# A change to a kernel

A Trainium2 kernel in raw Bass. Each change is traced through the code before it is run; then its result is given, and at the end why.

## The inputs

From the reference program:

~~~python
D_MODEL = 1024
BATCH = 1
SEQ = 256
DEPTH = 2
DEC_BATCH = 8
DEC_SEQ = 1
PAST_LEN = 2048
PAGE_SIZE = 128
D_CONV = D_MODEL
CONV_W = 3
N_HEADS = 4
D_MLSTM = 2 * D_MODEL
DV = D_MLSTM // N_HEADS
DK = DV // 2
D_QK = N_HEADS * DK
CHUNK = 64
D_FF = 2816
EPS = 1e-6
IN_SIZES = (D_CONV, D_CONV, D_CONV, D_QK, D_QK, D_MLSTM, D_MLSTM, N_HEADS, N_HEADS, D_MODEL, D_MODEL)
IN_COLS = 3 * D_CONV + 2 * D_QK + 2 * D_MLSTM + 2 * N_HEADS + 2 * D_MODEL
kernel_name = 'gated_conv_mlstm_macaron_step'
_drawn_inputs = setup_inputs
def setup_inputs(seed: int = 0) -> dict:
    key = jax.random.key(seed)
    ks = jax.random.split(key, 24)
    nrm = lambda k, shp, s: jax.random.normal(k, shp, jnp.float32) * s
    gain = lambda k, shp: 1.0 + 0.05 * jax.random.normal(k, shp, jnp.float32)
    return {
        'x_prompt': nrm(ks[0], (BATCH, SEQ, D_MODEL), 1.0),
        'x_sample': nrm(ks[1], (DEC_BATCH, DEC_SEQ, D_MODEL), 1.0),
        'state_conv': nrm(ks[2], (DEPTH, DEC_BATCH, CONV_W - 1, D_CONV), 1.0),
        'state_mlstm_c': nrm(ks[3], (DEPTH, DEC_BATCH, N_HEADS, DK, DV), 1.0),
        'state_mlstm_n': nrm(ks[4], (DEPTH, DEC_BATCH, N_HEADS, DK), 1.0),
        'state_mlstm_m': nrm(ks[5], (DEPTH, DEC_BATCH, N_HEADS), 1.0),
        'g_ffn1': gain(ks[6], (DEPTH, D_MODEL)),
        'w_ffn1_gu': nrm(ks[7], (DEPTH, D_MODEL, 2 * D_FF), D_MODEL ** -0.5),
        'w_ffn1_down': nrm(ks[8], (DEPTH, D_FF, D_MODEL), D_FF ** -0.5),
        'g_mix': gain(ks[9], (DEPTH, D_MODEL)),
        'w_in': nrm(ks[10], (DEPTH, D_MODEL, IN_COLS), D_MODEL ** -0.5),
        'w_conv': nrm(ks[11], (DEPTH, CONV_W, D_CONV), CONV_W ** -0.5),
        'b_igate': nrm(ks[12], (DEPTH, N_HEADS), 0.1),
        'b_fgate': jnp.linspace(3.0, 6.0, N_HEADS, dtype=jnp.float32) + nrm(ks[13], (DEPTH, N_HEADS), 0.1),
        'g_head': gain(ks[14], (DEPTH, D_MLSTM)),
        'w_proj_a': nrm(ks[15], (DEPTH, D_CONV, D_MODEL), D_CONV ** -0.5),
        'w_proj_b': nrm(ks[16], (DEPTH, D_MLSTM, D_MODEL), D_MLSTM ** -0.5),
        'w_out': nrm(ks[17], (DEPTH, D_MODEL, D_MODEL), D_MODEL ** -0.5),
        'g_ffn2': gain(ks[18], (DEPTH, D_MODEL)),
        'w_ffn2_gu': nrm(ks[19], (DEPTH, D_MODEL, 2 * D_FF), D_MODEL ** -0.5),
        'w_ffn2_down': nrm(ks[20], (DEPTH, D_FF, D_MODEL), D_FF ** -0.5),
        'g_final': gain(ks[21], (D_MODEL,)),
    }
def setup_inputs(seed=0):
    import zlib
    import numpy as np
    out = dict(_drawn_inputs(seed))
    spreads = {}
    factors = {'g_head': 2.923}
    for name, (base, spread) in spreads.items():
        noise = np.random.default_rng([zlib.crc32(name.encode()), seed]).standard_normal(out[name].shape)
        drawn = base * np.exp(spread * noise) if base else spread * noise
        out[name] = __import__('jax').numpy.asarray(drawn.astype(out[name].dtype))
    for name, factor in factors.items():
        out[name] = (out[name] * factor).astype(out[name].dtype)
    return out
~~~

## The kernel

This version passes the check below. Parts that the changes do not touch are left out, as marked.

~~~python
import concourse.bass as bass
from concourse import mybir
from contextlib import ExitStack
F32 = mybir.dt.float32
F32R = mybir.dt.float32r
ACT = mybir.ActivationFunctionType
ALU = mybir.AluOpType
P = 128
DEPTH = 2
D = 1024
NP, NS = 256, 8
T = NP + NS
H, DK, DV = 4, 256, 512
D_FF = 2816
EPS = 1e-6
KT = D // P
FT = D_FF // P
VT_TILES = H * DV // P
VPH = DV // P
KPH = DK // P
# ... lines 21 to 29 left out
FFN_CHUNKS = C_DOWN + DOWN_CHUNKS * DOWN_GROUPS
FFN_GROUPS = 2 * FFN_PAIRS + DOWN_GROUPS
UNIT_GROUPS = D // GW
C_IN = FFN_CHUNKS
C_PA = C_IN + 11 * UNIT_GROUPS * 2
# ... lines 35 to 47 left out
U_GB, U_GC, U_XA, U_Q, U_K, U_V, U_O = 0, 1, 2, 3, 4, 5, 7
# ... lines 49 to 55 stand in the diff
                  y_prompt, y_sample, conv_p, c_p, n_p, m_p, conv_s, c_s, n_s, m_s):
    with ExitStack() as ctx:
        def sb(name, shape, dt=F32):
            return ctx.enter_context(nc.sbuf_tensor(name, shape, dt))
        def sem(name):
            return ctx.enter_context(nc.semaphore(name))
        X = sb("residual", [P, KT, T])
# ... lines 63 to 68 left out
        QK = sb("q_k", [P, 2 * KT, T])
        GA, GM = QK[:, 0:KT, :], QK[:, KT:2 * KT, :]
        VH = sb("v_heads", [P, VT_TILES, T])
# ... lines 72 to 78 stand in the diff
        act_tmp = sb("act_tmp", [P, 2, T])
        val = sb("value_tmp", [P, 2, T])
        val2 = sb("value_tmp2", [P, 2, T])
        sq = sb("squares", [P, 2, T])
        sq_sum = sb("square_sums", [P, 2, T])
        rstd = sb("rstd", [P, T])
        stage = sb("stage", [P, 2, DV])
        ident = sb("identity", [P, P])
        ones = sb("ones", [P, P])
        causal = sb("causal_limit", [P, NP])
        eps = sb("eps", [P, 1])
# ... lines 90 to 92 left out
        bias_f = sb("bias_f", [H, DEPTH])
        wg = sb("gate_weights", [P, KT, 2 * H])
# ... lines 95 to 101 stand in the diff
        n_old = sb("n_old", [NS * H, DK])
        small = sb("small_transposed", [P, SM_END])
# ... lines 104 to 108 left out
        r_den = sb("sample_reciprocal", [P, H, NS])
        gate_s = sb("sample_gate", [P, VT_TILES, NS])
# ... lines 111 to 120 stand in the diff
        h_sq = val2[:, 1, 0:P].rearrange("p (h v b) -> p h v b", h=H, v=VPH)
# ... lines 122 to 128 left out
        gate_mx = U[0:H, 7, 0:NP]
# ... lines 130 to 136 stand in the diff
        x_rows = VH[:, 0:8, :].rearrange("p a t -> p (a t)")[:, 0:2 * D].rearrange("p (s d) -> p s d", s=2)
        xs_rows = VH[0:NS, 8:12, :].rearrange("p a t -> p (a t)")[:, 0:D]
# ... lines 139 to 141 left out
        ps = ctx.enter_context(nc.psum_tensor("psum", [P, 8, 512], F32))
        pair = [ps[:, 0:2, 0:T], ps[:, 2:4, 0:T]]
        V_BANK, S_BANK, T_BANK = 4, 5, 6
# ... lines 145 to 153 stand in the diff
        chunk_done = sem("chunk_done")
# ... lines 155 to 179 left out
        tr_done = sem("tokens_transposed")
        tr_free = [sem("tr_bank0_free"), sem("tr_bank1_free")]
# ... lines 182 to 186 left out
        score_done = sem("score_done")
        decay_arg = sem("decay_arg")
        decay_ready = sem("decay_ready")
# ... lines 190 to 200 stand in the diff
        np_copied = sem("n_prompt_copied")
        npt_done = sem("n_prompt_transposed")
# ... lines 203 to 210 stand in the diff
        num_done = sem("sample_num_done")
        hs_sum_ready = sem("sample_sum_ready")
# ... lines 213 to 218 left out
        stored = sem("stored")
# ... lines 220 to 225 stand in the diff
        block = ctx.enter_context(nc.Block())
# ... lines 227 to 250 left out
            def unit(l, c0, col):
                for j in range(8):
                    load(l, c0 + j, j % SLOTS, to(j % SLOTS), rows_of(w_in, l, CK * (j % 2), CK, col + GW * (j // 2)))
# ... lines 254 to 275 left out
        def _(pool):
# ... lines 277 to 288 left out
            with pool.Fori(0, DEPTH) as l:
# ... lines 290 to 304 stand in the diff
        def dve_split(dve, l, c, slot):
# ... lines 306 to 308 left out
# ... lines 309 to 314 stand in the diff
                act.wait_ge(chunk_done, 1 + l * CHUNKS + c)
                act_split(act, l, c + AHEAD, (j + AHEAD) % SLOTS)
# ... lines 317 to 367 left out
            with act.Fori(0, DEPTH) as l:
                def l1(c=0):
                    return l + (1 + c)
# ... lines 371 to 385 left out
                for part, w0 in enumerate((0, 32)):
                    ins = act.activation(wg_h[:, 0:KT * 36].rearrange("p (k c) -> p k c", c=36)[:, :, w0:w0 + H],
# ... lines 388 to 391 left out
                act.wait_ge(gate_exp_in, l1())
                act.activation(gate_ex, gate_na, ACT.Exp)
                act.drain()
# ... lines 395 to 400 stand in the diff
                def unit(c0, evac, sample=lambda g, s: None, last=lambda g: None):
                    for g in range(4):
                        for j in range(2):
                            sample(g, j)
                            ahead(l, c0 + 2 * g + j, 2 * g + j)
                        wait_group(l, c0 + 2 * g + 2)
                        evac(g)
                        last(g)
                with act.Fori(0, 2) as i:
                    unit(i * 8 + C_IN, lambda g: act.activation(
                        QK[:, bass.ds(i * 8 + 2 * g, 2), :], pair[g % 2], ACT.Copy).then_inc(pair_free[g % 2], 1))
                act.wait_ge(small_copied, l1())
# ... lines 413 to 436 stand in the diff
                    act.activation(v_rows[0:NS, (t - 12) * 512:(t - 11) * 512], ps[0:NS, T_BANK + t % 2, :],
# ... lines 438 to 480 stand in the diff
                act.wait_ge(npt_copied, l1())
                act.dma_start(n_p[bass.ds(l, 1), 0].rearrange("a h (kt p) -> (a h kt) p", p=P), np_row).then_inc(n_stored, 16)
                act.wait_ge(tail_copied, l1())
                act.dma_start(conv_p[bass.ds(l, 1), 0].rearrange("a r d -> (a r) d"),
                              stage[0:2, :, :].rearrange("p a b -> p (a b)")).then_inc(stage_stored[0], 16)
                act.dma_start(conv_s[bass.ds(l, 1), :, 1, :].rearrange("a b d -> (a b) d"),
                              stage[2:2 + NS, :, :].rearrange("p a b -> p (a b)")).then_inc(stage_stored[1], 16)
                def gate_evac(dst):
                    def evac(g):
                        act.activation(dst(g), pair[g % 2], ACT.Sigmoid).then_inc(pair_free[g % 2], 1)
                    return evac
                act.wait_ge(n_stored, 1 + l * (16 * (H + 1)) + 16 * (H + 1))
                with act.Fori(0, 2) as i:
# ... lines 494 to 505 stand in the diff
# ... lines 506 to 521 left out
            act.wait_ge(small_loaded, DEPTH * 16 * SMALL_LOADS)
            act.wait_ge(m_stored, 1 + DEPTH * 16 * 2)
# ... lines 524 to 531 stand in the diff
            norm_n = [0]
            def ahead(l, c, j):
                dve_split(dve, l, c + AHEAD, (j + AHEAD) % SLOTS)
# ... lines 535 to 599 left out
            with dve.Fori(0, DEPTH) as l:
                def l1(c=0):
                    return l + (1 + c)
# ... lines 603 to 640 left out
                def unit(c0, evac, sample=lambda g, s: None, last=lambda g: None):
                    for g in range(4):
                        for j in range(2):
                            sample(g, j)
                            ahead(l, c0 + 2 * g + j, 2 * g + j)
                        if evac:
                            wait_group(l, c0 + 2 * g + 2)
                            evac(g)
                        last(g)
# ... lines 650 to 670 left out
                def sample_state(n, s, b, h):
                    dve.wait_ge(c_scaled, l * (NS * H) + (n + 1))
                    dve.wait_ge(vbc_done, l * (NS * H) + (n + 1))
                    for kt in range(KPH):
# ... lines 675 to 686 stand in the diff
                    TT(v_rows[32:32 + NS, cols], ps[0:NS, T_BANK + t % 2, :], v_rows[0:NS, cols].bitcast(F32),
                       ALU.subtract).then_inc(tr_free[t % 2], 1)
                def head_decay(h):
                    dve.wait_ge(score_done, l * H + (h + 1))
                    STT(decay[:, 0:NP], ps[:, T_BANK + 1, 0:NP], aw_t[:, 0, 0, h:h + 1], causal[:, :], ALU.add, ALU.min)
                    STT(decay[:, NP:NP + P], ps[:, T_BANK + 1, P:NP], aw_t[:, 0, 1, h:h + 1], causal[:, 0:P],
                        ALU.add, ALU.min).then_inc(decay_arg, 1)
                    for st in range(2):
                        kk = k_tok[:, st, h * DK:(h + 1) * DK]
# ... lines 696 to 723 stand in the diff
                    TT(r_den[:, :, :], d, s_bc[:, :, 2, :], ALU.max)
# ... lines 725 to 727 left out
                    dve.reciprocal(r_den[:, :, :], r_den[:, :, :])
# ... lines 729 to 747 stand in the diff
                    dve.tensor_copy(u_keep[:, 2 * g:2 * g + 2, :], U[:, 2 * g:2 * g + 2, NP - 2:T])
                def gb_evac(g):
# ... lines 750 to 753 left out
                    for j in (1, 0):
                        dve.drain()
                        for f in range(2):
# ... lines 757 to 761 left out
                            STT(t, cv_t[:, k, :, j], w, t, ALU.mult, ALU.add)
# ... lines 763 to 782 stand in the diff
                        dve.wait_ge(pair_free[g % 2], 1 + l * (GROUPS // 2) + (i * 2 + (ORDER_G["o0"] // 2 + g // 2 + 1)))
# ... lines 784 to 789 left out
                        dve.tensor_copy(B_h[:, bass.ds(tile, 2), 0:NP], val[:, :, 0:NP])
# ... lines 791 to 799 stand in the diff
                dve.drain()
# ... lines 801 to 825 stand in the diff
                for v in range(VPH):
# ... lines 827 to 868 left out
        def _(pe):
# ... lines 870 to 920 left out
            with pe.Fori(0, DEPTH) as l:
                def l1(c=0):
                    return l + (1 + c)
# ... lines 924 to 935 left out
                def unit(c0, g0, before=lambda g, s: None, after=lambda g, s: None, end=lambda g: None):
                    for g in range(4):
                        for j in range(2):
                            before(g, j)
                            if j == 0:
                                group_free(l, g0 + g // 2, g % 2)
                            product(l, c0 + 2 * g + j, (2 * g + j) % SLOTS, CK, pair[g % 2], A_h, A_l, CK * j, j == 0, j == 1)
                            after(g, j)
                        end(g)
                with pe.Fori(0, 2) as i:
                    unit(i * 8 + C_IN, i * 2 + G_IN // 2)
# ... lines 947 to 953 stand in the diff
                for h in range(H):
                    at = SM_S + 24 * h
                    pe.matmul(ps[:, T_BANK, at:at + 24], ident[0:H, h:h + 1].broadcast_to([H, P]),
                              s_rows[:, :, :], start=True, stop=True)
                for kt in range(KPH):
                    at = SM_N + 32 * kt
# ... lines 960 to 980 left out
                def scores(h):
# ... lines 982 to 984 left out
                    else:
                        pe.wait_ge(av_read, l * H + h)
                    for st in range(2):
                        for kt in range(KPH):
# ... lines 989 to 1012 stand in the diff
                              v_rows[:, bass.ds(h * DV, DV)], start=True, stop=True).then_inc(vbc_done, 1)
                def numerator(n, s, b, h):
                    pe.wait_ge(c_new, 1 + l * (NS * H) + (n + 1))
                    for v in range(VPH):
                        for kt in range(KPH):
                            out = num_s[:, bass.ds(h, 1), v, b:b + 1].rearrange("p a c -> p (a c)")
                            q = q_s[:, bass.ds(h, 1), kt, b:b + 1].rearrange("p a c -> p (a c)")
                            ins = pe.matmul(out, C[s][:, kt, v * P:(v + 1) * P], q, start=kt == 0, stop=kt == KPH - 1)
                    ins.then_inc(num_done, 1)
                def sample_den():
                    pe.wait_ge(qn_ready, l1())
                    pe.matmul(den_s, ones[:, :], qn_sum[:, :, :], start=True, stop=True)
# ... lines 1025 to 1033 stand in the diff
                            pe.wait_ge(pair_free[p], 1 + l * (GROUPS // 2) + ORDER_G["gc"] // 2)
                    if i < 4:
                        for t in range(4 * i, 4 * i + 4):
                            tokens(t)
# ... lines 1038 to 1044 stand in the diff
                        scores((i - 3) // 2)
# ... lines 1046 to 1081 stand in the diff
                own_step(pe)
# ... lines 1083 to 1127 left out
~~~

## The check

Each version is built for the chip and then run in the instruction-level simulator with its race detector on. The run must end, and the outputs must be finite and agree with the reference within bounds. A version can fail by a data race, a semaphore race, a deadlock, NaN or inf, wrong values, a read of memory that it has not written, or a refusal by the build. The simulator fills memory that was never written with NaN and refuses most reads of bytes that still belong to an earlier tile. The race detector takes semaphore waits and drains, with what follows from them, as order. Queue order serves between TensorE's matmuls and transposes, except in the row-tile case below; on another engine it does not order a compute instruction's write after an earlier compute instruction's read, whatever the distance. It also counts as data races, when nothing orders them, two engines on one PSUM bank and 32-partition quadrant, reads included; two matmuls from different row tiles of one tiling mode into one bank and quadrant; and two Pool instructions in which different Q7 cores both read or both write the same 16 partitions, the cores being counted from each operand's start partition. A wait on an engine's compute instruction covers its earlier compute instructions. Most reads of SBUF or PSUM bytes last written under another tensor's name are refused, padding included.

## Change 1, to the kernel above

~~~diff
--- before.py
+++ after.py
@@ -49,7 +49,7 @@
 ORDER_G = {name: G_IN + UNIT_GROUPS * n for n, name in enumerate(["q", "k", "v0", "v1", "gc", "xa", "gb", "o0", "o1", "ga", "gm"])}
 PAR_FFN1, PAR_MIX, PAR_FFN2, PAR_CONV, PAR_HEAD, PARS = 0, 8, 16, 24, 48, 64
 OP_NORM1, OP_NORM2, OP_YA, OP_MIX, OP_NORM3, OPS = 0, 8, 16, 24, 32, 40
-SM_AW, SM_S, SM_N, SM_CV, SM_END = 0, 16, 112, 176, 304
+SM_AW, SM_S, SM_N, SM_CV, SM_END = 0, 24, 120, 184, 312
 NORMS = 3
 def build_program(nc, x_prompt, x_sample, state_conv, state_c, state_n, state_m, g_ffn1, w_gu1, w_dn1,
                   g_mix, w_in, w_conv, b_i, b_f, g_head, w_pa, w_pb, w_out, g_ffn2, w_gu2, w_dn2, g_final,
@@ -72,7 +72,8 @@
         k_tok = sb("k_tokens", [P, 2, H * DK])
         v_tok = sb("v_tokens", [P, 2, H * DV])
         U = sb("conv_input", [P, KT, T])
-        C = [sb(f"c_state{i}", [P, KPH, DV]) for i in range(2)]
+        C = [sb(f"c_state{i}", [P, KPH, DV]) for i in range(2)] + \
+            [v_tok[:, i // 2, (i % 2) * KPH * DV:(i % 2 + 1) * KPH * DV].rearrange("p (a b) -> p a b", a=KPH) for i in range(4)]
         raw = [sb(f"raw_ring{i}", [P, CHUNK]) for i in range(SLOTS)]
         hi = [sb(f"hi_ring{i}", [P, CHUNK], F32R) for i in range(SLOTS)]
         lo = [sb(f"lo_ring{i}", [P, CHUNK], F32R) for i in range(SLOTS)]
@@ -95,7 +96,6 @@
         wg_h = sb("gate_weights_hi", [P, KT * 36 + P - 36], F32R)
         wg_l = sb("gate_weights_lo", [P, KT * 36 + P - 36], F32R)
         rows = sb("head_rows", [H, 2, NP])
-        aw = sb("a_w_rows", [H, 2, NP])
         s_rows = sb("sample_rows", [H, 3, NS])
         m_new = sb("m_new", [H, NS])
         m_old = sb("m_old", [H, NS])
@@ -111,10 +111,12 @@
         h_sum = sb("sample_square_sum", [P, H, NS])
         u_keep = sb("conv_tail", [P, KT, 2 + NS])
         np_col = sb("n_prompt_columns", [P, H * KPH])
+        head_den = sb("head_denominators", [P, 2, H])
+        head_ms = sb("head_square_columns", [P, 2, H])
+        head_f = sb("head_factors", [P, 2, H])
         decay = sq[:, :, :].rearrange("p a t -> p (a t)")[:, 0:NP + P]
         score = val2[:, :, :].rearrange("p a t -> p (a t)")[:, 0:NP + P]
-        exp_m = sq_sum[:, 0, 0:NP]
-        head_r = sq_sum[:, 1, 0:NP]
+        diag = [t[:, :, :].rearrange("p a t -> p (a t)")[:, 0:4 * P].rearrange("p (s t) -> p s t", s=4) for t in (sq_sum, sq)]
         n_out = act_tmp[0:NS * H, 0, 0:DK]
         np_row = act_tmp[0:H * KPH, 1, 0:P]
         h_s = val2[:, 0, 0:P].rearrange("p (h v b) -> p h v b", h=H, v=VPH)
@@ -130,7 +132,8 @@
         gate_i = sq[0:H, 0, :]
         s_inter = sq[0:H, 1, 0:NS]
         conv_rows = VH[0:2 * NS, 0:4, :].rearrange("p a t -> p (a t)")[:, 0:D]
-        aw_t = small[:, SM_AW:SM_S].rearrange("p (kind st h) -> p kind st h", kind=2, st=2)
+        aw = VH[0:H, 12:15, 0:NP]
+        aw_t = small[:, SM_AW:SM_S].rearrange("p (kind st h) -> p kind st h", kind=3, st=2)
         s_bc = small[:, SM_S:SM_N].rearrange("p (h kind b) -> p h kind b", h=H, kind=3)
         n_t = small[:, SM_N:SM_CV].rearrange("p (kt b h) -> p kt b h", kt=KPH, b=NS)
         cv_t = small[:, SM_CV:SM_END].rearrange("p (t b j) -> p t b j", t=KT, b=NS)
@@ -145,9 +148,10 @@
         num_s = ps[:, S_BANK, 0:P].rearrange("p (h v b) -> p h v b", h=H, v=VPH)
         den_s = ps[:, S_BANK, P:P + H * NS]
         n_rows_ps = ps[0:NS * H, S_BANK, 256:512]
-        den_p = ps[:, S_BANK, 256:512]
-        np_ps = ps[:, S_BANK, 160:160 + H * KPH]
-        npt_ps = ps[0:H * KPH, S_BANK, 256:256 + P]
+        den_c = ps[:, S_BANK, 160:168].rearrange("p (st h) -> p st h", st=2)
+        ms_c = ps[:, S_BANK, 168:176].rearrange("p (st h) -> p st h", st=2)
+        np_ps = ps[:, T_BANK + 1, 0:H * KPH]
+        npt_ps = ps[0:H * KPH, V_BANK, 0:P]
         w_loaded = [sem(f"w_loaded{i}") for i in range(SLOTS)]
         split_hi = sem("split_hi")
         split_lo = sem("split_lo")
@@ -190,11 +194,11 @@
         score_ready = sem("score_ready")
         av_done = sem("av_done")
         av_read = sem("av_read")
-        head_sq = sem("head_squared")
-        head_sum_ready = sem("head_sum_ready")
-        head_sum = sem("head_sum_done")
+        columns_done = sem("columns_done")
+        columns_read = sem("columns_read")
         head_root = sem("head_root")
-        head_ready = sem("head_ready")
+        diag_ready = sem("diag_ready")
+        factors_done = sem("factors_done")
         cp_done = sem("c_prompt_done")
         cp_copied = sem("c_prompt_copied")
         np_done = sem("n_prompt_done")
@@ -203,8 +207,8 @@
         npt_copied = sem("n_prompt_rows_copied")
         tail_done = sem("tail_transposed")
         tail_copied = sem("tail_copied")
-        c_loaded = [sem("c_loaded0"), sem("c_loaded1")]
-        c_stored = [sem("c_stored0"), sem("c_stored1")]
+        c_loaded = [sem(f"c_loaded{i}") for i in range(6)]
+        c_stored = [sem(f"c_stored{i}") for i in range(6)]
         vbc_done = sem("value_broadcast")
         c_scaled = sem("c_scaled")
         c_new = sem("c_new")
@@ -220,6 +224,7 @@
         m_stored = sem("m_stored")
         stage_stored = [sem("stage_stored0"), sem("stage_stored1")]
         n_stored = sem("n_stored")
+        PER_SLOT = [8, 8, 4, 4, 4, 4]
         SMALL_LOADS = 5
         STAGE_STORES = H + 1
         PREP_LOADS = 3 + DEPTH * 5 + 3
@@ -290,15 +295,20 @@
                 pool.wait_ge(chunk_done, 1 + l * CHUNKS + C_IN)
                 own_step(pool)
                 pool.memset(v_rows[:, :].bitcast(F32), 0.0).then_inc(v_zero, 1)
-                def load_c(n, s, b, h):
-                    pool.wait_ge(num_done, l * (NS * H) + (n + 1))
-                    pool.wait_ge(c_stored[s], 1 + l * (16 * NS * H // 2) + (n - s) * 8)
+                def load_c(n, s, stores, b, h):
+                    pool.wait_ge(num_done, l * (NS * H) + (n + (1 if s < 2 else -1)))
+                    pool.wait_ge(c_stored[s], 1 + l * (16 * PER_SLOT[s]) + stores * 16)
                     pool.dma_start(C[s][:, :, :], state_c[bass.ds(l, 1), b, bass.ds(h, 1)].rearrange(
                         "x y (kt p) v -> p (x y kt) v", p=P)).then_inc(c_loaded[s], 16)
+                for n in range(12):
+                    load_c(n, n % 2, n // 2, 4 + n // H, n % H)
+                pool.wait_ge(cp_copied, l * (2 * H) + 2 * H)
                 with pool.Fori(0, H) as h:
-                    for g in range(4):
-                        for s in range(2):
-                            load_c(h * 8 + (2 * g + s), s, g + 4 * s, h)
+                    for b in range(4):
+                        load_c(h * 4 + (12 + b), 2 + b, h, b, h)
+                with pool.Fori(0, 2) as i:
+                    for x in range(2):
+                        load_c(i * 2 + (28 + x), x, i + 6, NS - 1, i * 2 + x)
         def act_split(act, l, c, slot):
             act.wait_ge(w_loaded[slot], l * (16 * CHUNKS // SLOTS) + (c - slot) * 4 + 16)
             act.activation(hi[slot][:, :], raw[slot][:, :], ACT.Copy).then_inc(split_hi, 1)
@@ -309,6 +319,10 @@
         def token_dst(t):
             n, dst = (t, k_tok) if t < 4 else (t - 4, v_tok)
             return dst[:, n % 2, (n // 2) * 512:(n // 2 + 1) * 512]
+        def l1_states(i, j):
+            if i < 4:
+                return ()
+            return (i - 4,) if i < 8 and j == 0 else (4 + 2 * (i - 8) + j,) if i >= 8 else ()
         @block.scalar
         def _(act):
             def ahead(l, c, j):
@@ -395,6 +409,7 @@
                 act.activation(gate_ln, gate_ex, ACT.Ln, bias=ones[0:H, 0:1]).then_inc(gate_log, 1)
                 act.wait_ge(gate_rows, l1())
                 act.activation(aw[:, 1, :], aw[:, 0, :], ACT.Exp, bias=rows[:, 0, NP - 1:NP])
+                act.activation(aw[:, 2, :], rows[:, 1, :], ACT.Exp, scale=-1.0)
                 act.activation(s_rows[:, :, :], s_rows[:, :, :], ACT.Exp).then_inc(gate_exps, 1)
                 act.dma_start(m_p[bass.ds(l, 1), 0, :].rearrange("a h -> h a"), rows[:, 1, NP - 1:NP], allow_slow_non_contiguous=True).then_inc(m_stored, 16)
                 act.dma_start(m_s[bass.ds(l, 1)].rearrange("a b h -> h (a b)"), m_new[:, :], allow_slow_non_contiguous=True).then_inc(m_stored, 16)
@@ -413,24 +428,23 @@
                 with act.Fori(0, 2) as i:
                     unit(i * 8 + (C_IN + 16), lambda g: act.activation(
                         VH[:, bass.ds(i * 8 + 2 * g, 2), :], pair[g % 2], ACT.Copy).then_inc(pair_free[g % 2], 1))
-                def scale_c(n, s, b, h):
-                    act.wait_ge(c_loaded[s], l * (16 * NS * H // 2) + (n - s) * 8 + 16)
+                def scale_c(n, s, stores, b, h):
+                    act.wait_ge(c_loaded[s], l * (16 * PER_SLOT[s]) + (stores * 16 + 16))
                     act.activation(C[s][:, :, :], C[s][:, :, :], ACT.Copy,
                                    scale=s_bc[:, bass.ds(h, 1), 0, b:b + 1].rearrange("p a c -> p (a c)")).then_inc(c_scaled, 1)
                 def store_c(n, s, b, h):
                     act.wait_ge(c_new, 1 + l * (NS * H) + (n + 1))
                     act.dma_start(c_s[bass.ds(l, 1), b, bass.ds(h, 1)].rearrange("x y (kt p) v -> p (x y kt) v", p=P),
                                   C[s][:, :, :]).then_inc(c_stored[s], 16)
-                def samples(i, h0):
-                    def step(g, s):
-                        scale_c((i + h0) * 8 + (2 * g + s), s, g + 4 * s, i + h0)
-                        if s:
-                            store_c((i + h0) * 8 + 2 * g, 0, g, i + h0)
-                    return step, lambda g: store_c((i + h0) * 8 + (2 * g + 1), 1, g + 4, i + h0)
+                def samples(i, n0):
+                    h = i + (n0 - 12) // 4
+                    def step(g, j):
+                        if j == 0:
+                            scale_c(i * 4 + (n0 + g), 2 + g, h, g, h)
+                    return step, lambda g: store_c(i * 4 + (n0 + g), 2 + g, g, h)
                 def token_copy(t):
-                    if t % 2 == 0:
-                        act.wait_ge(tr_done, l * 16 + (t + 1))
-                        act.activation(token_dst(t), ps[:, T_BANK + t % 2, :], ACT.Copy).then_inc(tr_free[t % 2], 1)
+                    act.wait_ge(tr_done, l * 16 + (t + 1))
+                    act.activation(token_dst(t), ps[:, T_BANK + t % 2, :], ACT.Copy).then_inc(tr_free[t % 2], 1)
                 def v_row_hi(t):
                     act.wait_ge(v_zero, l1())
                     act.wait_ge(tr_done, l * 16 + (t + 1))
@@ -438,43 +452,54 @@
                                    ACT.Copy).then_inc(v_hi, 1)
                 def head_exps(h):
                     act.wait_ge(decay_arg, l * H + (h + 1))
-                    act.activation(decay, decay, ACT.Exp)
-                    act.activation(exp_m, ps[:, T_BANK + 1, 256:512], ACT.Exp, scale=-1.0).then_inc(decay_ready, 1)
+                    act.activation(decay, decay, ACT.Exp).then_inc(decay_ready, 1)
                 def head_square(h):
-                    act.wait_ge(av_read, l * H + (h + 1))
+                    act.wait_ge(av_done, l * H + (h + 1))
+                    both = ps[:, T_BANK:T_BANK + 2, :].rearrange("p a (b t) -> p (a b) t", b=2)
                     if h == 0:
                         for s in range(2):
                             act.wait_ge(stage_stored[s], 1 + l * (16 * STAGE_STORES))
-                    act.activation(stage[:, :, :].rearrange("p a (b t) -> p (a b) t", b=2),
-                                   VH[:, VPH * h:VPH * h + VPH, 0:NP], ACT.Square).then_inc(head_sq, 1)
-                def head_roots(h):
-                    act.wait_ge(head_sum, l * H + (h + 1))
-                    act.activation(head_r, den_p, ACT.Sqrt, bias=eps[:, 0:1], scale=1.0 / DV).then_inc(head_root, 1)
+                    else:
+                        act.wait_ge(columns_done, l * H + h)
+                    act.activation(stage[:, :, :].rearrange("p a (b t) -> p (a b) t", b=2), both, ACT.Square)
+                    act.activation(VH[:, VPH * h:VPH * h + VPH, 0:NP], both, ACT.Copy).then_inc(av_read, 1)
+                def l1_state(i, j):
+                    for n in l1_states(i, j):
+                        scale_c(n, n % 2, n // 2, 4 + n // H, n % H)
                 def l1_last(i):
+                    for j in range(2):
+                        for n in l1_states(i, j):
+                            store_c(n, n % 2, 4 + n // H, n % H)
                     if i < 3:
                         for t in range(4 * i, 4 * i + 4):
                             token_copy(t)
                     if i == 3:
                         for t in range(12, 16):
                             v_row_hi(t)
-                    if i >= 3 and i % 2 == 1:
-                        if i < 11:
-                            head_exps((i - 3) // 2)
+                    if i >= 3 and i % 2 == 1 and i < 11:
+                        head_exps((i - 3) // 2)
                     if i >= 4 and i % 2 == 0:
                         head_square((i - 4) // 2)
-                    if i >= 5 and i % 2 == 1:
-                        head_roots((i - 5) // 2)
                 def nothing(g):
                     pass
                 unit(C_IN + 32, lambda g: act.activation(U[:, 2 * g:2 * g + 2, :], pair[g % 2], ACT.Copy)
                      .then_inc(pair_free[g % 2], 1), last=l1_last)
-                unit(C_IN + 40, nothing, last=lambda g: l1_last(4 + g))
-                unit(C_IN + 48, nothing, last=lambda g: l1_last(8 + g))
+                unit(C_IN + 40, nothing, lambda g, j: l1_state(4 + g, j), lambda g: l1_last(4 + g))
+                unit(C_IN + 48, nothing, lambda g, j: l1_state(8 + g, j), lambda g: l1_last(8 + g))
                 act.wait_ge(n_out_ready, l1())
                 for h in range(H):
                     act.dma_start(n_s[bass.ds(l, 1), :, h, :].rearrange("a b k -> (a b) k"),
                                   n_out[h * NS:(h + 1) * NS, :]).then_inc(n_stored, 16)
+                act.wait_ge(columns_done, l * H + H)
                 for n in range(2 * H):
+                    act.wait_ge(cp_done, l * (2 * H) + (n + 1))
+                    if n == 2:
+                        act.wait_ge(columns_read, l1())
+                        act.activation(head_ms[:, :, :], head_ms[:, :, :], ACT.Sqrt, bias=eps[:, 0:1],
+                                       scale=1.0 / DV).then_inc(head_root, 1)
+                    if n >= 2:
+                        act.wait_ge(stage_stored[n % 2], 1 + l * (16 * STAGE_STORES) + 16 * (n // 2))
+                    act.activation(stage[:, n % 2, :], ps[:, T_BANK + n % 2, :], ACT.Copy).then_inc(cp_copied, 1)
                     act.wait_ge(cp_copied, l * (2 * H) + (n + 1))
                     act.dma_start(c_p[bass.ds(l, 1), 0, n // 2, (n % 2) * P:(n % 2 + 1) * P, :].rearrange("a p v -> p (a v)"),
                                   stage[:, n % 2, :]).then_inc(stage_stored[n % 2], 16)
@@ -494,12 +519,15 @@
                     def o_evac(g):
                         act.wait_ge(b_ready, 1 + l * 9 + (i * 4 + g))
                         act.activation(act_tmp[:, :, :], pair[g % 2], ACT.Sigmoid).then_inc(pair_free[g % 2], 1)
-                    unit(i * 8 + (C_IN + 56), o_evac, *samples(i, 0))
+                    unit(i * 8 + (C_IN + 56), o_evac, *samples(i, 12))
                 with act.Fori(0, 2) as i:
-                    unit(i * 8 + (C_IN + 72), gate_evac(lambda g: QK[:, bass.ds(i * 8 + 2 * g, 2), :]), *samples(i, 2))
+                    unit(i * 8 + (C_IN + 72), gate_evac(lambda g: QK[:, bass.ds(i * 8 + 2 * g, 2), :]), *samples(i, 20))
                 with act.Fori(0, 2) as i:
-                    for j in range(4):
-                        ahead(l, i * 4 + (C_PA + j), j)
+                    for x in range(2):
+                        scale_c(i * 2 + (28 + x), x, i + 6, NS - 1, i * 2 + x)
+                        for j in range(2):
+                            ahead(l, i * 4 + (C_PA + 2 * x + j), 2 * x + j)
+                        store_c(i * 2 + (28 + x), x, NS - 1, i * 2 + x)
                 act.wait_ge(hs_sum, l1())
                 act.activation(r_den[:, :, :], den_s, ACT.Sqrt, bias=eps[:, 0:1], scale=1.0 / DV).then_inc(hs_root, 1)
                 with act.Fori(0, 4) as i:
@@ -524,8 +552,8 @@
             for s in range(2):
                 act.wait_ge(stage_stored[s], 1 + DEPTH * 16 * STAGE_STORES)
             act.wait_ge(n_stored, 1 + DEPTH * 16 * (H + 1))
-            for s in range(2):
-                act.wait_ge(c_stored[s], 1 + DEPTH * 16 * NS * H // 2)
+            for s in range(6):
+                act.wait_ge(c_stored[s], 1 + DEPTH * 16 * PER_SLOT[s])
         @block.vector
         def _(dve):
             TT, STT, TS = dve.tensor_tensor, dve.scalar_tensor_tensor, dve.tensor_scalar
@@ -675,12 +703,11 @@
                         w = wk_s[:, bass.ds(h, 1), kt, b:b + 1].rearrange("p a c -> p (a c)")
                         ins = STT(C[s][:, kt, :], ps[:, V_BANK, :], w, C[s][:, kt, :], ALU.mult, ALU.add)
                     ins.then_inc(c_new, 1)
-                def samples(i, h0):
-                    return lambda g, s: sample_state((i + h0) * 8 + (2 * g + s), s, g + 4 * s, i + h0)
-                def token_copy(t):
-                    if t % 2 == 1:
-                        dve.wait_ge(tr_done, l * 16 + (t + 1))
-                        dve.tensor_copy(token_dst(t), ps[:, T_BANK + t % 2, :]).then_inc(tr_free[t % 2], 1)
+                def samples(i, n0):
+                    return lambda g, j: sample_state(i * 4 + (n0 + g), 2 + g, g, i + (n0 - 12) // 4) if j == 0 else None
+                def l1_state(i, j):
+                    for n in l1_states(i, j):
+                        sample_state(n, n % 2, 4 + n // H, n % H)
                 def v_row_lo(t):
                     dve.wait_ge(v_hi, l * 4 + (t - 11))
                     cols = slice((t - 12) * 512, (t - 11) * 512)
@@ -696,28 +723,34 @@
                         TS(kk, kk, aw_t[:, 1, st, h:h + 1], None, ALU.mult)
                     dve.wait_ge(decay_ready, l * H + (h + 1))
                     STT(score, ps[:, T_BANK, 0:NP + P], DK ** -0.5, decay, ALU.mult, ALU.mult).then_inc(score_ready, 1)
-                def head_values(h):
-                    dve.wait_ge(av_done, l * H + (h + 1))
-                    TT(head_r, den_p, exp_m, ALU.max)
-                    dve.drain()
-                    STT(head_r, den_p, -1.0, head_r, ALU.mult, ALU.max)
-                    dve.drain()
-                    dve.reciprocal(head_r, head_r)
-                    dve.drain()
-                    for v in range(VPH):
-                        ins = TT(VH[:, VPH * h + v, 0:NP], ps[:, T_BANK + v // 2, (v % 2) * NP:(v % 2 + 1) * NP], head_r, ALU.mult)
-                    ins.then_inc(av_read, 1)
-                    dve.wait_ge(head_sq, l * H + (h + 1))
-                    TT(stage[:, 0, :], stage[:, 0, :], stage[:, 1, :], ALU.add)
-                    dve.drain()
-                    TT(decay[:, 0:NP], stage[:, 0, 0:NP], stage[:, 0, NP:2 * NP], ALU.add).then_inc(head_sum_ready, 1)
-                def head_norm(h):
-                    dve.wait_ge(head_root, l * H + (h + 1))
-                    dve.reciprocal(head_r, head_r)
-                    dve.drain()
-                    for v in range(VPH):
-                        t = VH[:, VPH * h + v, 0:NP]
-                        TT(t, t, head_r, ALU.mult)
+                def head_factors():
+                    dve.wait_ge(columns_done, l * H + H)
+                    TT(head_den[:, :, :], den_c, aw_t[:, 2, :, :], ALU.max)
+                    dve.tensor_copy(head_ms[:, :, :], ms_c)
+                    dve.drain()
+                    STT(head_den[:, :, :], den_c, -1.0, head_den[:, :, :], ALU.mult, ALU.max)
+                    dve.drain()
+                    dve.reciprocal(head_den[:, :, :], head_den[:, :, :])
+                    dve.drain()
+                    TT(head_ms[:, :, :], head_ms[:, :, :], head_den[:, :, :], ALU.mult)
+                    dve.drain()
+                    TT(head_ms[:, :, :], head_ms[:, :, :], head_den[:, :, :], ALU.mult).then_inc(columns_read, 1)
+                    dve.wait_ge(head_root, l1())
+                    dve.reciprocal(head_f[:, :, :], head_ms[:, :, :])
+                    dve.drain()
+                    TT(head_f[:, :, :], head_f[:, :, :], head_den[:, :, :], ALU.mult)
+                    for half in range(2):
+                        if half == 0:
+                            dve.drain()
+                        for x in range(4):
+                            ins = TS(diag[half][:, x, :], ident[:, :], head_f[:, x % 2, 2 * half + x // 2:2 * half + x // 2 + 1], None, ALU.mult)
+                        ins.then_inc(diag_ready, 1)
+                def head_scale():
+                    for h in range(H):
+                        dve.wait_ge(factors_done, l * 2 + (h // 2 + 1))
+                        for v in range(VPH):
+                            t = VH[:, VPH * h + v, 0:NP]
+                            ins = TT(t, t, ps[:, T_BANK + h // 2, (h % 2) * NP:(h % 2 + 1) * NP], ALU.mult)
                 def sample_den():
                     dve.wait_ge(den_done, l1())
                     d = den_s.rearrange("p (h b) -> p h b", h=H)
@@ -729,19 +762,12 @@
                     dve.wait_ge(n_stored, 1 + l * (16 * (H + 1)))
                     dve.tensor_copy(n_out, n_rows_ps).then_inc(n_out_ready, 1)
                 def l1_last(i):
-                    if i < 3:
-                        for t in range(4 * i, 4 * i + 4):
-                            token_copy(t)
                     if i == 3:
                         for t in range(12, 16):
                             v_row_lo(t)
                         sample_den()
                     if i >= 3 and i % 2 == 1 and i < 11:
                         head_decay((i - 3) // 2)
-                    if i >= 4 and i % 2 == 0:
-                        head_values((i - 4) // 2)
-                    if i >= 5 and i % 2 == 1:
-                        head_norm((i - 5) // 2)
                 def xa_evac(g):
                     TT(U[:, 2 * g:2 * g + 2, :], U[:, 2 * g:2 * g + 2, :], pair[g % 2], ALU.mult).then_inc(pair_free[g % 2], 1)
                     dve.drain()
@@ -763,20 +789,18 @@
                     dve.drain()
                     TT(U[:, 2 * g:2 * g + 2, :], val[:, :, :], pair[g % 2], ALU.mult).then_inc(pair_free[g % 2], 1)
                 unit(C_IN + 32, None, last=l1_last)
-                unit(C_IN + 40, xa_evac, last=lambda g: l1_last(4 + g))
-                unit(C_IN + 48, gb_evac, last=lambda g: l1_last(8 + g))
+                unit(C_IN + 40, xa_evac, lambda g, j: l1_state(4 + g, j), lambda g: l1_last(4 + g))
+                unit(C_IN + 48, gb_evac, lambda g, j: l1_state(8 + g, j), lambda g: l1_last(8 + g))
                 dve.wait_ge(np_done, l1())
                 dve.tensor_copy(np_col[:, :], np_ps).then_inc(np_copied, 1)
-                for n in range(2 * H):
-                    dve.wait_ge(cp_done, l * (2 * H) + (n + 1))
-                    dve.wait_ge(stage_stored[n % 2], 1 + l * (16 * STAGE_STORES) + 16 * (n // 2))
-                    dve.tensor_copy(stage[:, n % 2, :], ps[:, T_BANK + n % 2, :]).then_inc(cp_copied, 1)
+                head_factors()
                 dve.wait_ge(npt_done, l1())
                 dve.tensor_copy(np_row, npt_ps).then_inc(npt_copied, 1)
                 dve.wait_ge(tail_done, l1())
                 for s in range(2):
                     dve.wait_ge(stage_stored[s], 1 + l * (16 * STAGE_STORES) + 16 * H)
                 dve.tensor_copy(stage[0:2 + NS, :, :], ps[0:2 + NS, T_BANK:T_BANK + 2, :]).then_inc(tail_copied, 1)
+                head_scale()
                 with dve.Fori(0, 2) as i:
                     def o_evac(g):
                         tile = i * 8 + 2 * g
@@ -791,9 +815,9 @@
                         dve.drain()
                         TT(B_l[:, bass.ds(tile, 2), 0:NP], val[:, :, 0:NP], B_h[:, bass.ds(tile, 2), 0:NP].bitcast(F32),
                            ALU.subtract).then_inc(b_ready, 1)
-                    unit(i * 8 + (C_IN + 56), o_evac, samples(i, 0))
+                    unit(i * 8 + (C_IN + 56), o_evac, samples(i, 12))
                 with dve.Fori(0, 2) as i:
-                    unit(i * 8 + (C_IN + 72), None, samples(i, 2))
+                    unit(i * 8 + (C_IN + 72), None, samples(i, 20))
                 wait_group(l, C_PA)
                 for q in range(4):
                     dve.tensor_copy(A_h[:, 2 * q:2 * q + 2, :], U[:, 2 * q:2 * q + 2, :])
@@ -801,25 +825,26 @@
                 for q in range(4):
                     TT(A_l[:, 2 * q:2 * q + 2, :], U[:, 2 * q:2 * q + 2, :], A_h[:, 2 * q:2 * q + 2, :].bitcast(F32),
                        ALU.subtract).then_inc(operand_ready, 2)
-                dve.wait_ge(num_done, l * (NS * H) + (NS * H + 2))
-                for v in range(VPH):
-                    TT(h_s[:, :, v, :], num_s[:, :, v, :], r_den[:, :, :], ALU.mult)
-                dve.drain()
-                TT(h_sq[:, :, :, :], h_s[:, :, :, :], h_s[:, :, :, :], ALU.mult)
-                dve.drain()
-                for v in range(1, VPH - 1):
-                    TT(h_sum[:, :, :], h_sq[:, :, v, :], h_sq[:, :, 0, :] if v == 1 else h_sum[:, :, :], ALU.add)
-                    dve.drain()
-                TT(h_sum[:, :, :], h_sum[:, :, :], h_sq[:, :, VPH - 1, :], ALU.add).then_inc(hs_sum_ready, 1)
                 def pa_evac(g):
                     dst = GA[:, bass.ds(i * 4 + 2 * g, 2), :]
                     TT(dst, dst, pair[g % 2], ALU.mult).then_inc(pair_free[g % 2], 1)
                 with dve.Fori(0, 2) as i:
                     for g in range(2):
+                        sample_state(i * 2 + (28 + g), g, NS - 1, i * 2 + g)
                         for j in range(2):
                             ahead(l, i * 4 + (C_PA + 2 * g + j), 2 * g + j)
                         wait_group(l, i * 4 + (C_PA + 2 * g + 2))
                         pa_evac(g)
+                dve.wait_ge(num_done, l * (NS * H) + (NS * H + 2))
+                for v in range(VPH):
+                    TT(h_s[:, :, v, :], num_s[:, :, v, :], r_den[:, :, :], ALU.mult)
+                dve.drain()
+                TT(h_sq[:, :, :, :], h_s[:, :, :, :], h_s[:, :, :, :], ALU.mult)
+                dve.drain()
+                for v in range(1, VPH - 1):
+                    TT(h_sum[:, :, :], h_sq[:, :, v, :], h_sq[:, :, 0, :] if v == 1 else h_sum[:, :, :], ALU.add)
+                    dve.drain()
+                TT(h_sum[:, :, :], h_sum[:, :, :], h_sq[:, :, VPH - 1, :], ALU.add).then_inc(hs_sum_ready, 1)
                 dve.wait_ge(hs_root, l1())
                 dve.reciprocal(h_sum[:, :, :], r_den[:, :, :])
                 dve.drain()
@@ -947,7 +972,7 @@
                 pe.wait_ge(gate_exps, l1())
                 pe.wait_ge(small_loaded, l * (16 * SMALL_LOADS) + 16 * SMALL_LOADS)
                 own_step(pe)
-                for kind in range(2):
+                for kind in range(3):
                     for st in range(2):
                         at = SM_AW + kind * 8 + st * 4
                         pe.transpose(ps[:, T_BANK, at:at + H], aw[:, kind, st * P:(st + 1) * P], ident[0:H, 0:H])
@@ -989,24 +1014,29 @@
                             pe.matmul(ps[:, T_BANK, st * NP:st * NP + NP - st * P],
                                       QK[:, KT + h * KPH + kt, st * P:(st + 1) * P],
                                       QK[:, h * KPH + kt, st * P:NP], start=kt == 0, stop=kt == KPH - 1)
-                    for r in range(2):
-                        ins = pe.matmul(ps[:, T_BANK + 1, r * NP:(r + 1) * NP], ident[0:H, h:h + 1].broadcast_to([H, P]),
-                                        rows[:, r, :], start=True, stop=True)
-                    ins.then_inc(score_done, 1)
+                    pe.matmul(ps[:, T_BANK + 1, 0:NP], ident[0:H, h:h + 1].broadcast_to([H, P]),
+                              rows[:, 0, :], start=True, stop=True).then_inc(score_done, 1)
                 def values(h):
                     pe.wait_ge(score_ready, l * H + (h + 1))
-                    if h:
-                        pe.wait_ge(head_root, l * H + h)
-                    for v in range(VPH + 1):
-                        out = den_p if v == VPH else ps[:, T_BANK + v // 2, (v % 2) * NP:(v % 2 + 1) * NP]
+                    for v in range(VPH):
+                        out = ps[:, T_BANK + v // 2, (v % 2) * NP:(v % 2 + 1) * NP]
                         for st in range(2):
-                            w = ones[:, :] if v == VPH else v_tok[:, st, h * DV + v * P:h * DV + (v + 1) * P]
+                            w = v_tok[:, st, h * DV + v * P:h * DV + (v + 1) * P]
                             ins = pe.matmul(out[:, st * P:NP], w, score[:, st * NP:st * NP + NP - st * P],
                                             start=st == 0, stop=st == 1)
                     ins.then_inc(av_done, 1)
-                def head_sums(h):
-                    pe.wait_ge(head_sum_ready, l * H + (h + 1))
-                    pe.matmul(den_p, ones[:, :], decay[:, 0:NP], start=True, stop=True).then_inc(head_sum, 1)
+                    for tt in range(2):
+                        for st in range(tt + 1):
+                            at = st * NP + (tt - st) * P
+                            pe.matmul(den_c[:, tt, h:h + 1], score[:, at:at + P], ones[:, 0:1], start=st == 0, stop=st == tt)
+                def head_columns(h):
+                    pe.wait_ge(av_read, l * H + (h + 1))
+                    for tt in range(2):
+                        for v in range(VPH):
+                            at = (v % 2) * NP + tt * P
+                            ins = pe.matmul(ms_c[:, tt, h:h + 1], stage[:, v // 2, at:at + P], ones[:, 0:1],
+                                            start=v == 0, stop=v == VPH - 1)
+                    ins.then_inc(columns_done, 1)
                 def broadcast_v(n, b, h):
                     pe.wait_ge(c_new, 1 + l * (NS * H) + n)
                     pe.matmul(ps[:, V_BANK, :], pick[:, b:b + 1].broadcast_to([P, P]),
@@ -1025,9 +1055,16 @@
                     for kt in range(KPH):
                         ins = pe.transpose(n_rows_ps[:, kt * P:(kt + 1) * P], n_new[:, kt, :, :].rearrange("p h b -> p (h b)"), ident[:, :])
                     ins.then_inc(den_done, 1)
-                def samples(i, h0):
-                    return (lambda g, s: broadcast_v((i + h0) * 8 + (2 * g + s), g + 4 * s, i + h0),
-                            lambda g, s: numerator((i + h0) * 8 + (2 * g + s), s, g + 4 * s, i + h0))
+                def samples(i, n0):
+                    h = i + (n0 - 12) // 4
+                    return (lambda g, j: None if j else broadcast_v(i * 4 + (n0 + g), g, h),
+                            lambda g, j: numerator(i * 4 + (n0 + g), 2 + g, g, h) if j else None)
+                def l1_before(i, j):
+                    for n in l1_states(i, j):
+                        broadcast_v(n, 4 + n // H, n % H)
+                def l1_after(i, j):
+                    for n in l1_states(i, j) if i >= 8 else l1_states(i, 0) if j else ():
+                        numerator(n, n % 2, 4 + n // H, n % H)
                 def l1_end(i):
                     if i == 0:
                         for p in range(2):
@@ -1038,7 +1075,7 @@
                     if i == 3:
                         sample_den()
                     if i >= 5 and i % 2 == 1:
-                        head_sums((i - 5) // 2)
+                        head_columns((i - 5) // 2)
                     if i >= 3 and i % 2 == 1 and i < 11:
                         if i == 3:
                             pe.wait_ge(n_out_ready, l1())
@@ -1046,36 +1083,47 @@
                     if i >= 4 and i % 2 == 0:
                         values((i - 4) // 2)
                 unit(C_IN + 32, ORDER_G["gc"] // 2, end=l1_end)
-                unit(C_IN + 40, ORDER_G["xa"] // 2, end=lambda g: l1_end(4 + g))
-                unit(C_IN + 48, ORDER_G["gb"] // 2, end=lambda g: l1_end(8 + g))
-                pe.wait_ge(head_root, l * H + H)
+                unit(C_IN + 40, ORDER_G["xa"] // 2, lambda g, j: l1_before(4 + g, j), lambda g, j: l1_after(4 + g, j),
+                     lambda g: l1_end(4 + g))
+                unit(C_IN + 48, ORDER_G["gb"] // 2, lambda g, j: l1_before(8 + g, j), lambda g, j: l1_after(8 + g, j),
+                     lambda g: l1_end(8 + g))
                 for n in range(H * KPH):
                     for st in range(2):
                         ins = pe.matmul(np_ps[:, n:n + 1], k_tok[:, st, n * P:(n + 1) * P], ones[:, 0:1], start=st == 0, stop=st == 1)
                 ins.then_inc(np_done, 1)
                 for n in range(H * KPH):
                     h = n // KPH
-                    pe.wait_ge(av_read, l * H + H) if n < 2 else pe.wait_ge(cp_copied, l * (2 * H) + (n - 1))
+                    if n == 1:
+                        pe.wait_ge(np_copied, l1())
+                    if n >= 2:
+                        pe.wait_ge(cp_copied, l * (2 * H) + (n - 1))
                     for st in range(2):
                         ins = pe.matmul(ps[:, T_BANK + n % 2, :], k_tok[:, st, n * P:(n + 1) * P],
                                         v_tok[:, st, h * DV:(h + 1) * DV], start=st == 0, stop=st == 1)
                     ins.then_inc(cp_done, 1)
-                pe.wait_ge(np_copied, l1())
                 pe.transpose(npt_ps, np_col[:, :], ident[:, :]).then_inc(npt_done, 1)
                 pe.wait_ge(cp_copied, l * (2 * H) + 2 * H)
                 for k in range(KT):
                     ins = pe.transpose(ps[0:2 + NS, T_BANK + k // 4, (k % 4) * P:(k % 4 + 1) * P], u_keep[:, k, :], ident[:, :])
                 ins.then_inc(tail_done, 1)
+                pe.wait_ge(tail_copied, l1())
+                for half in range(2):
+                    pe.wait_ge(diag_ready, l * 2 + (half + 1))
+                    for x in range(4):
+                        ins = pe.matmul(ps[:, T_BANK + half, x * P:(x + 1) * P], ones[:, :], diag[half][:, x, :], start=True, stop=True)
+                    ins.then_inc(factors_done, 1)
                 with pe.Fori(0, 2) as i:
-                    unit(i * 8 + (C_IN + 56), i * 2 + ORDER_G["o0"] // 2, *samples(i, 0))
+                    unit(i * 8 + (C_IN + 56), i * 2 + ORDER_G["o0"] // 2, *samples(i, 12))
                 with pe.Fori(0, 2) as i:
-                    unit(i * 8 + (C_IN + 72), i * 2 + ORDER_G["ga"] // 2, *samples(i, 2))
+                    unit(i * 8 + (C_IN + 72), i * 2 + ORDER_G["ga"] // 2, *samples(i, 20))
                 with pe.Fori(0, 2) as i:
                     for g in range(2):
+                        broadcast_v(i * 2 + (28 + g), NS - 1, i * 2 + g)
                         group_free(l, i + G_PA // 2, g)
                         for j in range(2):
                             operand(l, OP_YA + CK * (j + 1))
                             product(l, i * 4 + (C_PA + 2 * g + j), 2 * g + j, CK, pair[g], A_h, A_l, CK * j, j == 0, j == 1)
+                        numerator(i * 2 + (28 + g), g, NS - 1, i * 2 + g)
                 pe.wait_ge(hs_sum_ready, l1())
                 pe.matmul(den_s, ones[:, :], h_sum[:, :, :], start=True, stop=True).then_inc(hs_sum, 1)
                 pe.wait_ge(b_ready, 1 + l * 9 + 9)
~~~

### Trace

**Step 1. Inventory of hunks.**
- `SM_*`: AW grows 16 to 24 columns, later offsets +8, `small` to 312.
- `C`: four slots added, as views of `v_tok`.
- `aw` buffer removed; `head_den`, `head_ms`, `head_f`, `diag` added; `exp_m`, `head_r` removed.
- `aw` is now `VH[0:H, 12:15, 0:NP]`, `aw_t` has three kinds.
- `den_c`, `ms_c` in S_BANK 160:176; `np_ps` to T_BANK+1; `npt_ps` to V_BANK.
- Semaphores `columns_done`, `columns_read`, `diag_ready`, `factors_done` added; `c_loaded`, `c_stored` become six; `PER_SLOT` added.
- Pool: 12 loads on slots 0/1, 16 on slots 2..5, 4 on slots 0/1.
- Scalar: `aw[:, 2]`, new state schedule, all token copies, square plus copy, c_p copies, square root.
- Vector: `head_factors`, `head_scale`, sample steps moved, sample sums moved after the PA loop.
- Tensor: three kinds, column sums, diag broadcasts, sample steps moved.

**Step 2. Small columns.** `at = SM_AW + kind * 8 + st * 4` ends at 16+4+4 = 24 = SM_S. SM_S plus 96 is 120, plus 64 is 184, plus 128 is 312, below 512 columns. Layout agrees.

**Step 3. `aw` inside VH.** Does a V evacuation overwrite it before PE transposes it? The scalar engine has `act.wait_ge(small_copied, l1())` before the loop writing VH. `conv_rows` is VH tiles 0:4, disjoint from 12:15. The write of row 0 and the waits before it are left out.

**Step 4. State numbering.** `l1_states`: i=4..7 gives n=0..3 at j=0; i=8 gives 4,5; i=11 gives 10,11. These cover b=4..6 for all heads. `samples(i, 12)` gives n=12+4i+g, h=i; `samples(i, 20)` gives n=20+4i+g, h=i+2; both with b=g. The tail gives 28..31, b=7, h=2i+x. All 32 pairs appear once. Slots 0/1 hold six plus two = 8, slots 2..5 hold 4, as in `PER_SLOT`.

**Step 5. Hang in the state pipeline?** For n=2 the pool wait is `num_done` >= 3 and one store on slot 0. The final wait for `NS * H + 2` shows a base of 2, so 3 means one numerator. Numerator 0 runs after i=4, j=1, and `store_c(0)` comes in `l1_last(4)`, both before n=2 at i=6. For n=6 at i=9, numerator 4 ran after (8, 0) and store 4 in `l1_last(8)`. For n=16 on slot 2 the wait is 15, thirteen numerators, and one store. No cycle.

**Step 6. `broadcast_v(0)` at i=4.** It reads `v_rows` on a `c_new` count already met. PE waited `n_out_ready` at i=3, and that increment follows `v_row_lo` for t=12..15 on the vector engine. Ordered.

**Step 7. Head loop, PSUM.** Head 0: `scores(0)` at i=3, `values(0)` at i=4 after `score_ready`, the scalar square and copy of both T banks after `av_done`, then `av_read`, `head_columns(0)` at i=5 and `scores(1)` behind `av_read`. The `den_c` matmuls come after the `av_done` increment; is `score` overwritten under them? The next vector write follows `score_done` of h+1, which PE increments later. Offsets 0, 128, 256 match `score`. `stage` is rewritten after `columns_done` reaches h. All `den_c` and `ms_c` groups are opened and closed one at a time, so the bank-wide clearing of written bits, which the Trainium skill's PSUM page describes, harms no open group.

**Step 8. S_BANK readers.** `head_factors` waits for `columns_done` = H. Numerator 11 is issued in `after(11, 1)`, before `head_columns(3)` in `end`. The next numerator, 12, needs a `c_new` that the vector engine posts later. Separate.

**Step 9. Moved banks.** `np_ps` is written after the `av_read` of head 3. At n=1 PE waits `np_copied` before reusing T_BANK+1. `npt_ps` in V_BANK follows numerator 11's `c_new` wait, and `broadcast_v(12)` follows `tail_copied`, posted after the vector read of `npt_ps`. Closed.

**Step 10. Factors.** The scalar engine at n=2 waits `columns_read`, which the vector engine posts without needing any c_p copy. `diag` x = 2(h%2)+st lands at column x*128 of bank T+h//2, exactly what `head_scale` reads. PE writes the banks after `tail_copied`.

**Step 11. Slots 2..5, entering.** The first load waits `cp_copied` = 8 in the layer. PE's last read of `v_tok` precedes the eighth `cp_done`. The load is ordered after all layer-0 reads.

**Step 12. Slots 2..5, leaving.** Who holds back the next `v_tok` write while a store still reads it? In layer 0, n=24..27 end with `store_c(i * 4 + (n0 + g), 2 + g, g, h)`, DMAs that read `v_tok` and bring `c_stored[2..5]` from 49 to 65. The next writer is layer 1's scalar `token_copy(t)`, t=4..11, via `token_dst` into `v_tok` columns 0..1023, both halves. Its only wait is `act.wait_ge(tr_done, l * 16 + (t + 1))`, a PE count. These columns cover the bytes of all four slots.

Waits on `c_stored[2..5]` at 65 are two: pool `load_c` in layer 1 for n=12..15, which sits behind `cp_copied` = 16, long after the copies; and the kernel tail. The left-out lines are unchanged from a version whose `c_stored` had two entries, so they cannot name entries 2 to 5.

**Step 13. Can another wait imply it?** Issuing from the same queue is no completion: the Trainium skill's DMA page says semaphores are the ordering an author has. Later stores n=28..31 are waited by the pool through `c_stored[0/1]` before layer 1's first state loads, but the scalar engine first meets `c_loaded` at i=4, after the token copies of i=0..2. `stage_stored` is waited at i=4 too, and `n_stored` waits shown for layer 0 predate these stores. Nothing shown links the store's read to the copy.

**Step 14. Remaining place.** After `head_scale` there is no printed drain before `o_evac` reads VH; the lines of `o_evac` in between are left out, so this stays open and is not needed.

**Step 15. Weighing.** Arithmetic, counts and banks agree, and no hang was found. In simulated time the stores should finish long before layer 1's copies, so values would be right, yet from the lines shown the ordering is likely absent on every schedule. The forecast is a data race on `v_tok` between a layer-0 state store from slots 2..5 and a layer-1 scalar token copy.

Verdict before the run: it fails with a data race (chance of passing: 10 in 100).

### Result

The version failed with a data race.

~~~text
RaceCondition: Single-core race (core 0)
READ(v_heads) without proper synchronization with prior op WRITE(v_heads) which is DVE instruction #347, but this READ is only synchronized with DVE instructions through #346.
Prior Instruction I-4739 : DVE TensorTensor wait:S[factors_done]>=R[DVE_tmp_4736] out=[dt.float32@v_heads_set:[[4224, 128], [1, 256]]] in=[dt.float32@v_heads_set:[[4224, 128], [1, 256]], dt.float32@psum_set+3072:[[4096, 128], [1, 256]]] op=AluOpType.mult 
Current Instruction I-4819 : DVE TensorScalarPtr out=[dt.float32@value_tmp_set:[[528, 128], [1, 256]]] in=[dt.float32@act_tmp_set:[[528, 128], [1, 256]], dt.float32@parameters_set:R[DVE_tmp_4826][[136, 128], [1, 1]], dt.float32@v_heads_set:R[DVE_tmp_4832][[4224, 128], [1, 256]]] op0=AluOpType.mult reverse0=False op1=AluOpType.mult reverse1=False apply_transpose=False is_tensor_scalar_addr=False is_scalar_tensor_tensor=True is_tensor_tensor_scan=False negate_second_output=False 
~~~

## Trying a fix

Step 14 names this place: DVE #347, I-4739, is `head_scale`'s first product into `v_heads`; I-4819, in `o_evac`, reads it, synchronized only through #346. A drain must separate them. Step 12's unordered `v_tok` reuse needs `c_stored[2..5]` waits before layer 1's first copy there, `t == 4`.

~~~diff
--- before.py
+++ after.py
@@ -444,4 +444,7 @@
                     return step, lambda g: store_c(i * 4 + (n0 + g), 2 + g, g, h)
                 def token_copy(t):
+                    if t == 4:
+                        for s in range(2, 6):
+                            act.wait_ge(c_stored[s], 1 + l * (16 * PER_SLOT[s]))
                     act.wait_ge(tr_done, l * 16 + (t + 1))
                     act.activation(token_dst(t), ps[:, T_BANK + t % 2, :], ACT.Copy).then_inc(tr_free[t % 2], 1)
@@ -802,4 +805,5 @@
                 dve.tensor_copy(stage[0:2 + NS, :, :], ps[0:2 + NS, T_BANK:T_BANK + 2, :]).then_inc(tail_copied, 1)
                 head_scale()
+                dve.drain()
                 with dve.Fori(0, 2) as i:
                     def o_evac(g):
~~~

The drain completes all sixteen products before any output-gate read. The new waits ask for 1 in layer 0 and 65 in layer 1, the counts the pool also uses; those stores need nothing from layer 1, so no cycle arises. Later stores on these slots follow the waits in the scalar stream. The risk is a further fault behind the first, such as a left-out read that relied on a moved wait. Chance of passing: 77 in 100.

The patched version passed the check.

The run confirms a pass with both edits; the version was not run on a chip. The drain cures the reported race. "A drain must separate them" is too strict: a wait before the read whose chain starts at the last of those products or at a later compute instruction would also have served. The `c_stored` waits play no part in it and are order beyond that need. "Unordered `v_tok` reuse" is a guess at left-out lines and stays unproven. The waits give up any overlap of layer 0's stores on slots 2 to 5 with layer 1's copies from `t == 4` on.

## Why change 1 failed

The rule comes from the check: on the vector engine only a wait or a `drain` orders a read after an earlier write.

Before the change `head_norm` wrote VH ahead of the vector engine's `cp_copied` increments. PE waited for those, then posted `tail_done`, which the vector engine awaited. Now the waits in between, `factors_done`, `vbc_done` and others, cover the vector engine's work only through `tail_copied`, posted before `head_scale()`. The message says the same: the read is synchronized only through #346, and the first product is #347.

On the chip, the Trainium skill's VectorE page reports stale same-engine reads with no semaphore, but one intervening DVE op removed them. Here more products and the state step intervene, so this pair is likely checker only (not run).

The trace in hindsight. The outcome was reached by a wrong cause: steps 12, 13 and 15 blamed `v_tok`, and the race reported is on VH. Step 15's "absent on every schedule" leaned on left-out lines. The patched version adds waits at that very place, so its pass does not bear the claim out.

Step 14 named the real place, then set it aside as "not needed"; the result settles that doubt.

Step 12's "columns 0..1023" is false: t=4..11 gives n=0..7, `n // 2` up to 3, so columns 0..2047. Its count of two waits at 65 is also false: the kernel tail waits for 1 + 2 * 16 * 4 = 129, so only the pool's layer-1 loads for n=12..15 wait at 65. Its claim that unchanged left-out lines cannot name entries 2 to 5 does not hold either, since such a line could loop over the whole list.

The remaining counts in steps 2 to 11 recompute as written.

To carry over. When a vector write or a later vector read of the same bytes is moved, or a wait between them goes, look for a drain between the two or a wait before the read whose chain starts at or after the write. One is enough, if the wait's chain starts at a compute instruction; waits whose chains start earlier do not help.
